# A change to a kernel

A Trainium2 kernel in raw Bass. Each change is traced through the code before it is run; then its result is given, and at the end why.

## The inputs

From the reference program:

~~~python
D_MODEL = 1024
BATCH = 1
SEQ = 512
DEPTH = 1
ATT_HEADS = 8
ATT_HEAD_DIM = 64
IDX_HEADS = 8
IDX_HEAD_DIM = 64
TOPK_MAX = 256
Q_BLOCK = 128
RET_HEADS = 4
RET_HEAD_DIM = 128
RET_CHUNK = 128
ROPE_THETA = 10000.0
ATT_WIDTH = ATT_HEADS * ATT_HEAD_DIM
RET_WIDTH = RET_HEADS * RET_HEAD_DIM
MIX_WIDTH = ATT_WIDTH + RET_WIDTH
IN_SPLITS = (ATT_WIDTH, ATT_WIDTH, ATT_WIDTH, IDX_HEADS * IDX_HEAD_DIM, IDX_HEAD_DIM, IDX_HEADS,
             RET_WIDTH, RET_WIDTH, RET_WIDTH, RET_WIDTH)
IN_WIDTH = sum(IN_SPLITS)
N_GROUPS = 4
EXPERTS_PER_GROUP = 8
N_EXPERTS = N_GROUPS * EXPERTS_PER_GROUP
EXPERT_TOPK = 2
D_EXPERT = 256
N_MOD = 6
EPS = 1e-6
kernel_name = 'hybrid_dsa_retention_hmoe_block'
_drawn_inputs = setup_inputs
def setup_inputs(seed: int = 0) -> dict:
    key = jax.random.key(seed)
    ks = jax.random.split(key, 20)
    f32 = jnp.float32
    nrm = lambda k, shape, s: jax.random.normal(k, shape, f32) * s
    L = DEPTH
    x = jax.random.normal(ks[0], (BATCH, SEQ, D_MODEL), f32)
    c = jax.random.normal(ks[1], (BATCH, D_MODEL), f32)
    positions = (jax.random.randint(ks[2], (BATCH, 1), 0, 1024) + jnp.arange(SEQ)[None, :]).astype(jnp.int32)
    return {
        'x': x,
        'c': c,
        'positions': positions,
        'g_pre_mix': 1.0 + nrm(ks[3], (L, D_MODEL), 0.05),
        'w_ada': nrm(ks[4], (L, D_MODEL, N_MOD * D_MODEL), 0.5 * D_MODEL ** -0.5),
        'b_ada': nrm(ks[5], (L, N_MOD * D_MODEL), 0.02),
        'w_in': nrm(ks[6], (L, D_MODEL, IN_WIDTH), D_MODEL ** -0.5),
        'w_out': nrm(ks[7], (L, MIX_WIDTH, D_MODEL), MIX_WIDTH ** -0.5),
        'g_post_mix': 1.0 + nrm(ks[8], (L, D_MODEL), 0.05),
        'g_pre_ffn': 1.0 + nrm(ks[9], (L, D_MODEL), 0.05),
        'w_group': nrm(ks[10], (L, D_MODEL, N_GROUPS), D_MODEL ** -0.5),
        'b_group': nrm(ks[11], (L, N_GROUPS), 0.01),
        'w_expert': nrm(ks[12], (L, D_MODEL, N_EXPERTS), D_MODEL ** -0.5),
        'b_expert': nrm(ks[13], (L, N_EXPERTS), 0.01),
        'w_gate_exp': nrm(ks[14], (L, N_EXPERTS, D_MODEL, D_EXPERT), D_MODEL ** -0.5),
        'w_up_exp': nrm(ks[15], (L, N_EXPERTS, D_MODEL, D_EXPERT), D_MODEL ** -0.5),
        'w_down_exp': nrm(ks[16], (L, N_EXPERTS, D_EXPERT, D_MODEL), D_EXPERT ** -0.5),
        'g_post_ffn': 1.0 + nrm(ks[17], (L, D_MODEL), 0.05),
    }
def setup_inputs(seed=0):
    import zlib
    import numpy as np
    out = dict(_drawn_inputs(seed))
    spreads = {}
    factors = {'b_group': 3.057, 'b_expert': 2.802, 'g_post_ffn': 3.832}
    for name, (base, spread) in spreads.items():
        noise = np.random.default_rng([zlib.crc32(name.encode()), seed]).standard_normal(out[name].shape)
        drawn = base * np.exp(spread * noise) if base else spread * noise
        out[name] = __import__('jax').numpy.asarray(drawn.astype(out[name].dtype))
    for name, factor in factors.items():
        out[name] = (out[name] * factor).astype(out[name].dtype)
    return out
~~~

## The kernel

This version passes the check below. Parts that the changes do not touch are left out, as marked.

~~~python
from contextlib import ExitStack
import math
import numpy as np
import concourse.bass as bass
from concourse import mybir
P = 128
D = 1024
S = 512
NB = S // P
KD = D // P
HEADS, DH = 8, 64
RHEADS, RDH = 4, 128
TOPK = min(256, S // 4)
NG, EPG = 4, 8
NE = NG * EPG
F = 256
KF = F // P
EPS = 1e-6
NEG = -1.0e30
TAKEN = -3.0e38
IDX_SCALE = (HEADS ** -0.5) * (DH ** -0.5)
ATT_SCALE = DH ** -0.5
MAGIC = 1.5 * 2.0 ** 23
TWO_PI = (6.28125, 0.0019350051879882812, 3.019916050268e-07)
# ... lines 25 to 31 stand in the diff
PAIRED = FIXED + WIDE
UNITS = ([(p, p + 1) for p in range(0, FIXED, 2)] + [(p, p + 1) for p in range(PAIRED, PAIRED + AHEAD, 2)]
         + [(p,) for p in range(FIXED, PAIRED)] + [(p, p + 1) for p in range(PAIRED + AHEAD, NE, 2)])
NU = len(UNITS)
ORDER = [p for places in UNITS for p in places]
POS = {p: n for n, p in enumerate(ORDER)}
UNIT_OF = {p: u for u, places in enumerate(UNITS) for p in places}
SLOT_OF = {p: POS[p] % SLOTS for p in ORDER}
TURN_OF = {p: POS[p] // SLOTS for p in ORDER}
LET_IN = {u: [p for p in ORDER[SLOTS:] if UNIT_OF[ORDER[POS[p] - SLOTS]] == u] for u in range(NU)}
NT = NU + NOV
NOBODY = 8 * S
assert NEARLY <= FIXED and SLOTS <= FIXED
RING = 4
CHUNK = KD * 512
SLOT = KD * F * 2 + KF * D
ALU = mybir.AluOpType
ACT = mybir.ActivationFunctionType
AX = mybir.AxisListType.X
# ... lines 51 to 63 left out
C_ID, C_CAUSAL, C_LT, C_ONES, C_FREQ, C_IOTA = 0, 128, 256, 384, 512, 576
# ... lines 65 to 69 left out
NCONST = C_ZERO + 1
# ... lines 71 to 91 left out
class Plan:
    def __init__(self):
        self.bank, self.before, last = {}, {}, {}
        self.tp, self.sc, self.rope, self.unit, self.scores = {}, {}, {}, {}, 0
        self.v = {}
        def use(name, bank, width=1):
# ... lines 98 to 104 left out
        def score(name, counted=True):
# ... lines 106 to 190 left out
def build(nc, t, out):
    plan = Plan()
    steps = plan.steps
    with ExitStack() as ctx:
        def sb(name, words, dt=F32, parts=P):
            return ctx.enter_context(nc.sbuf_tensor(name, [parts, words], dt))
        def sem(name):
            return ctx.enter_context(nc.semaphore(name))
        psum = ctx.enter_context(nc.psum_tensor("psum", [P, 8 * 512], F32))
        ps = [psum[:, i * 512:(i + 1) * 512] for i in range(8)]
        ring = sb("ring", RING * SLOT)
# ... lines 202 to 209 stand in the diff
        cst = sb("cst", NCONST)
        cosT = sb("cosT", NB * 64)
        sinT = sb("sinT", NB * 64)
        sm = sb("sm", 256)
        rb = sb("rb", 36)
        posi = sb("posi", NB, I32)
        pid_t = sb("pid_t", NT, U32)
        tok_t = sb("tok_t", NT, U32)
        ctl = sb("ctl", NOV + 1 + NE, I32)
        gix = sb("gix", 1, U32)
        six = sb("six", 1, U32)
        x3 = xs[:, :].rearrange("p (b d) -> p b d", b=NB)
        hT3 = hT[:, :].rearrange("p (k t) -> p k t", k=KD)
        ident = cst[:, C_ID:C_ID + P]
        ones = cst[:, C_ONES:C_ONES + P]
# ... lines 225 to 227 left out
        qiT = work[:, 6144:8192].rearrange("p (c t) -> p c t", c=4)
        kiT = work[:, 8192:8704]
        decay = xs[:, 2048:4096].rearrange("p (h t) -> p h t", h=RHEADS)
        xn = work[:, 0:4096].rearrange("p (b d) -> p b d", b=NB)
        accA = work[:, 4096:6144].rearrange("p (m n) -> p m n", m=2)
        ato = work[:, 6144:8192].rearrange("p (b e) -> p b e", b=NB)
        Rsb = work[:, 0:2048].rearrange("p (b e) -> p b e", b=NB)
        def tail(s):
            return ring[:, s * SLOT + CHUNK:(s + 1) * SLOT]
        qrT = tail(0).rearrange("p (c t) -> p c t", c=4)
        krT = tail(1).rearrange("p (c t) -> p c t", c=4)
        vr = tail(2).rearrange("p (b e) -> p b e", b=NB)
        gr = tail(3).rearrange("p (b e) -> p b e", b=NB)
        def chunk(n, cols=512):
# ... lines 242 to 250 stand in the diff
        cc, sc_, cg, cb = cols(0, 8), cols(8, 8), cols(16, 8), cols(24, 16)
        gs1, sh1 = cols(40, 8), cols(48, 8)
        ss1, r1 = cols(56, 4), cols(60, 4)
        posf = cols(64, 4)
# ... lines 255 to 267 left out
        landed = [sem(f"landed{s}") for s in range(RING)]
# ... lines 269 to 272 left out
        half_in = [sem(f"half_in{s}") for s in range(RING)]
# ... lines 274 to 278 left out
        unit_done, tp_done, sc_done, o_done = sem("unit_done"), sem("tp_done"), sem("sc_done"), sem("o_done")
        rope_ab, roped = sem("rope_ab"), sem("roped")
        evac = sem("evac")
# ... lines 282 to 286 left out
        R_ready, ret_ss, ret_sq, ret_ready = sem("R_ready"), sem("ret_ss"), sem("ret_sq"), sem("ret_ready")
# ... lines 288 to 290 left out
        res_ready, res_ss, res_sq = sem("res_ready"), sem("res_ss"), sem("res_sq")
        h2_ready = sem("h2_ready")
        h2_out = [sem("h2_out0"), sem("h2_out1")]
        g_sub, g_exped, d_sub, d_exped = sem("g_sub"), sem("g_exped"), sem("d_sub"), sem("d_exped")
        oh_ready, rank_done, slot_ready, table_done, tok_ready = (
# ... lines 296 to 302 stand in the diff
        xt_mm, xt_ev, ht_mm, ht_ev = sem("xt_mm"), sem("xt_ev"), sem("ht_mm"), sem("ht_ev")
        gu_mm, gu_exp, gu_step, hid_ready = sem("gu_mm"), sem("gu_exp"), sem("gu_step"), sem("hid_ready")
        y_mm, y_evA, y_evV = sem("y_mm"), sem("y_evA"), sem("y_evV")
        y_out = [sem("y_out0"), sem("y_out1")]
# ... lines 307 to 320 left out
        h2_dram = nc.dram_tensor("h2_rows", [S, D], F32, kind="Internal").ap()
        y_dram = nc.dram_tensor("pair_rows", [2 * S, D], F32, kind="Internal").ap()
# ... lines 323 to 336 left out
        def bank(use):
            return ps[plan.bank[use]]
        def read_out(use):
# ... lines 340 to 350 left out
            return {"modA": lambda: (gs_ready, 2),
# ... lines 352 to 358 left out
                    "rank": lambda: (early_ready, 1),
                    "wout": lambda: (mix_n, use[1] + 1)}[kind]()
        def take(pe, use):
            for earlier in plan.before[use]:
                pe.wait_ge(*read_out(earlier))
            return ps[plan.bank[use]]
        def used_up(item):
            kind, what = item
            if kind == "ada":
                return ada_done, what + 1
            if kind == "in":
                return unit_done, plan.unit[("unit", what, NB - 1)] + 1
# ... lines 371 to 377 stand in the diff
        HID = [work[:, 2560 + i * F:2560 + (i + 1) * F] for i in range(2)]
        HT = [work[:, 8192 + i * KF * P:8192 + (i + 1) * KF * P].rearrange("p (i c) -> p i c", i=KF) for i in range(2)]
        XT_BANK, GU_BANK, HT_BANK, Y_BANK = (2, 3), (4, 5), 1, (0, 6, 7)
        YG = [at.rearrange("p (j d) -> p j d", j=2) for at in (work[:, 4 * D:6 * D], work[:, 6 * D:8 * D],
                                                               hT[:, 0:2 * D], hT[:, 2 * D:4 * D])]
        def load_gate_up(sp, e, s, signal):
            w = KD * F
            at = gate_and_up(s)
            sp.dma_start(at[:, 0:w], pick(wg_d, e)).then_inc(signal, 16)
            sp.dma_start(at[:, w:2 * w], pick(wu_d, e)).then_inc(signal, 16)
        def load_down(sp, e, s, signal):
            sp.dma_start(down_rows(s), pick(wd_d, e)).then_inc(signal, 16)
        def pick(ap, e):
            return ap[e, :, :] if isinstance(e, int) else ap[bass.ds(e, 1), :, :].rearrange("a p n -> (a p) n")
        def land(eng, n):
            eng.wait_ge(landed[n % RING], 16 * (n // RING + 1))
        def iT(h, j):
            at = (0, 512, 896, 1152)[j] + (h % 2) * 1280
# ... lines 396 to 398 left out
        def each_overflow(eng, work_on):
            eng.wait_ge(ctl_ready, 1)
            count = eng.value_load(ctl[0:1, NOV:NOV + 1], min_val=0, max_val=NOV)
# ... lines 402 to 404 left out
        RELU = [retbuf[:, i * 512:(i + 1) * 512] for i in range(2)]
        SMX = [xs[:, i * 512:(i + 1) * 512] for i in range(2)]
        PEX = [xs[:, 1024 + i * 512:1536 + i * 512] for i in range(2)]
        PTS = [retbuf[:, 1536 + i * 512:2048 + i * 512] for i in range(2)]
        NH = len(AHEADS)
        MIXN = [work[:, i * D:(i + 1) * D] for i in range(2)]
        H2 = [work[:, i * D:(i + 1) * D] for i in (2, 7)]
        G2 = work[:, 3 * D:4 * D]
        H2T = [work[:, (4 + i) * D:(5 + i) * D].rearrange("p (k t) -> p k t", k=KD) for i in range(2)]
        JUNK = work[:, 6 * D:7 * D]
# ... lines 415 to 421 stand in the diff
        EL, EMAX, ET, EM, O1, EL2, EMAX2, O2 = (rt(512, EPG), rt(544, 1), rt(548, EPG), rt(580, 1), rt(584, EPG),
# ... lines 423 to 449 stand in the diff
            for n, (kind, what) in enumerate(ITEMS):
                s = n % RING
                if n >= RING:
                    sp.wait_ge(*used_up(ITEMS[n - RING]))
                if kind == "ada":
                    cuts = (0, KD // 4, KD // 2, KD) if n == RING - 1 else (0, KD // 2, KD) if n < RING else (0, KD)
# ... lines 456 to 469 left out
            sp.wait_ge(sc_done, plan.sc[("idx",) + IHEADS[-1]] + 1)
            sp.dma_start(w_router[:, :, 0:NG], w_grp).then_inc(router_in, 16)
            sp.dma_start(w_router[:, :, NG:NG + NE], w_exp).then_inc(router_in, 16)
            for e in (0, 3):
                sp.wait_ge(*used_up(LAST_IN[e]))
                load_gate_up(sp, e, e, gu_in[e])
            sp.wait_ge(tp_done, plan.tp[("pt", NH - 1)] + 1)
            sp.wait_ge(it_ready, NB * RHEADS)
            sp.dma_start(x3, t["x"].rearrange("a (b p) d -> (a p) b d", p=P)).then_inc(x_again, 16)
# ... lines 479 to 484 stand in the diff
                load_down(sp, e, e, down_in[e])
            sp.wait_ge(h2_ready, NB)
# ... lines 487 to 492 stand in the diff
                    if place not in named:
                        if len(named) == FIXED:
                            sp.wait_ge(order_ready, 1)
                        named[place] = sp.value_load(ctl[0:1, NOV + 1 + place:NOV + 2 + place], min_val=0,
                                                     max_val=NE - 1)
                    sp.wait_ge(gu_mm, u + 1)
                    load_gate_up(sp, named[place], SLOT_OF[place], gu_in[SLOT_OF[place]])
                for place in LET_IN.get(u - 1, []):
                    sp.wait_ge(y_mm, 2 * u)
                    load_down(sp, named[place], SLOT_OF[place], down_in[SLOT_OF[place]])
            sp.wait_ge(y_mm, 2 * NU)
            def overflow(o):
                sp.wait_ge(ov_go, o + 1)
                e = sp.value_load(ctl[0:1, bass.ds(o, 1)], min_val=0, max_val=NE - 1)
# ... lines 507 to 514 left out
        def _(pe):
# ... lines 516 to 528 left out
            def turn(name, b):
# ... lines 530 to 536 left out
                mm.then_inc(tp_done, 1)
# ... lines 538 to 560 left out
            for b in range(NB):
# ... lines 562 to 564 left out
                for k in range(KD - 2):
                    mm = turn_in(k, b)
                    if b == NB - 1:
                        mm.then_inc(tp_done, 1)
            for k in range(KD - 2, KD):
# ... lines 570 to 572 left out
                mm.then_inc(tp_done, 1)
            def mod(m):
                pe.wait_ge(ada_done, 2 * m + 2)
                for n in range(2):
                    o = take(pe, ("MOD", m, n))
                    pe.matmul(o[:, :], ones, accB[:, n * 512:(n + 1) * 512], start=True, stop=True).then_inc(mod_done, 1)
# ... lines 579 to 602 left out
            def turn_ret(b):
# ... lines 604 to 607 left out
                mm.then_inc(tp_done, 1)
# ... lines 609 to 616 left out
            def att_turn(u):
# ... lines 618 to 622 left out
                mm.then_inc(tp_done, 1)
# ... lines 624 to 634 left out
            def turn_att(b):
# ... lines 636 to 639 left out
                mm.then_inc(tp_done, 1)
# ... lines 641 to 643 left out
            def project():
# ... lines 645 to 659 left out
                def turn_h2(b):
                    pe.wait_ge(h2_ready, b + 1)
                    for q in range(2):
# ... lines 663 to 666 left out
                        mm.then_inc(tp_done, 1)
                def route(b):
                    pe.wait_ge(*brought(("h2", b, 1)))
# ... lines 670 to 683 left out
                for b in range(NB + 1):
# ... lines 685 to 688 left out
                    if b == NB:
                        mod(5)
                        stream(take(pe, ("rank",)), 1)
                    if 1 <= b <= NB:
                        turn_h2(b - 1)
                route(NB - 1)
# ... lines 695 to 703 stand in the diff
                stream(ps[0], 3)
                pe.wait_ge(early_ready, 1)
                o = take(pe, ("early",))
                for n in range(2 * NB):
                    mm = pe.matmul(o[:, 0:FIRST_UNITS], EARLY_IN[:, n, :], EARLY_PAIR[:, :, n], start=(n == 0),
# ... lines 709 to 711 left out
            def late_rows():
                pe.wait_ge(slot_ready, 1)
                o = take(pe, ("table",))
                for n in range(2 * NB):
                    mm = pe.matmul(o[:, 0:2 * NT], IN_ROW[:, n, :], IN_BOTH[:, n, :, :], start=(n == 0),
                                   stop=(n == 2 * NB - 1))
                mm.then_inc(table_done, 1)
            for s in steps:
# ... lines 720 to 734 left out
                    ret_scores(s[1])
                elif s[0] == "reto":
                    ret_values(s[1])
                elif s[0] == "attt":
                    turn_att(s[1])
# ... lines 740 to 750 stand in the diff
            def both(slot):
                return gate_and_up(slot).rearrange("p (m k n) -> p k m n", m=2, k=KD)
            def down_of(slot):
                return down_rows(slot).rearrange("p (i n) -> p i n", i=KF)
            def gate_up(u):
                for place in UNITS[u]:
                    pe.wait_ge(gu_in[SLOT_OF[place]], 32 * (TURN_OF[place] + 1))
# ... lines 758 to 762 left out
                for k in range(KD):
                    for h, place in enumerate(UNITS[u]):
                        rows = slice(h * n, (h + 1) * n)
# ... lines 766 to 776 left out
            def down(u):
                for place in UNITS[u]:
                    pe.wait_ge(down_in[SLOT_OF[place]], 16 * (TURN_OF[place] + 1))
                pe.wait_ge(ht_ev, u + 1)
                r = P // len(UNITS[u])
                for n in range(2):
# ... lines 783 to 786 left out
                    for i in range(KF):
                        for h, place in enumerate(UNITS[u]):
                            rows = slice(h * r, (h + 1) * r)
# ... lines 790 to 804 left out
            def overflow(o):
                pe.wait_ge(ov_x, o * 16 + 16)
                rows = XG[0].rearrange("p (q k) -> p k q", k=KD)
# ... lines 808 to 826 left out
            pe.wait_ge(y_evA, NU)
            pe.wait_ge(y_evV, NU)
            each_overflow(pe, overflow)
        @block.scalar
        def _(act):
# ... lines 832 to 847 left out
            a.activation(r1, ss1, ACT.Sqrt, bias=eps, scale=1.0 / D).then_inc(x_sq, 1)
# ... lines 849 to 851 left out
            def bring(use, dst):
                act.wait_ge(tp_done, plan.tp[use] + 1)
# ... lines 854 to 859 left out
            for k in range(0, KD, 2):
                act.wait_ge(tp_done, k + 1)
# ... lines 862 to 864 left out
            a.activation(sinT[:, :], sinT[:, :], ACT.Sin).then_inc(trig_ready, 1)
            a.activation(cosT[:, :], cosT[:, :], ACT.Sin).then_inc(trig_ready, 1)
            act.dma_start(G1, prow(t["g_post_mix"], D)).then_inc(post_in, 16)
            act.dma_start(S2, prow(t["g_pre_ffn"], D)).then_inc(post_in, 16)
            act.dma_start(rb[:, 0:NG], prow(t["b_group"], NG)).then_inc(post_in, 16)
            act.dma_start(rb[:, NG:NG + NE], prow(t["b_expert"], NE)).then_inc(post_in, 16)
            into = {"qi": qiT, "qr": qrT, "kr": krT, "ka": kaT, "qa": qaT}
            for s in steps:
                if s in plan.v:
                    name, b = s[1:]
                    act.wait_ge(unit_done, plan.unit[s] + 1)
                    a.activation((vr if name == "vr" else va)[:, b, :], bank(s)[:, :], ACT.Copy).then_inc(v_ready, 1)
                elif s[0] == "unit" and s[1] == "gr":
                    act.wait_ge(unit_done, plan.unit[s] + 1)
                    a.activation(gr[:, s[2], :], bank(s)[:, :], ACT.Exp, scale=-1.0).then_inc(g_exp, 1)
# ... lines 880 to 885 left out
                elif s[0] == "idx":
                    b, h = s[1:]
                    i, n = IHEADS.index((b, h)), (b + 1) * P
                    act.wait_ge(sc_done, plan.sc[s] + 1)
                    if i >= 2:
                        act.wait_ge(relu_used, i - 1)
                    a.activation(RELU[i % 2][:, 0:n], bank(s)[:, 0:n], ACT.Relu).then_inc(relu_ready, 1)
                elif s[0] == "att":
# ... lines 894 to 897 left out
                    if u >= 2:
                        act.wait_ge(tp_done, plan.tp[("pt", u - 2)] + 1)
# ... lines 900 to 906 left out
                elif s[0] == "attt":
                    if s[1] == 0:
                        act.wait_ge(unit_done, len(plan.unit))
                    bring(s, hT3[:, 0:4, s[1] * P:(s[1] + 1) * P])
                elif s[0] == "reto":
                    h = s[1]
                    if h == 0:
                        act.wait_ge(sc_done, plan.sc[("att", NH - 1)] + 1)
                        act.dma_start(G2, prow(t["g_post_ffn"], D)).then_inc(g2_in, 16)
                    act.wait_ge(o_done, NH + h + 1)
                    a.activation(Rsb[:, :, h * RDH:(h + 1) * RDH],
                                 bank(s)[:, :].rearrange("p (b e) -> p b e", b=NB), ACT.Copy).then_inc(R_ready, 1)
                elif s[0] == "RETN":
                    act.wait_ge(ret_ss, RHEADS)
# ... lines 921 to 923 left out
                elif s[0] == "OUT":
                    for b in range(NB + 1):
                        if b < NB:
                            w = plan.bank[("wout", b)] * 512
                            act.wait_ge(wout_done, b + 1)
                            a.activation(JUNK, psum[:, w:w + D], ACT.Square, accum_out=ssm[:, b:b + 1]).then_inc(mix_ss, 1)
                            act.wait_ge(mix_ss, b + 1)
                            a.activation(rm[:, b:b + 1], ssm[:, b:b + 1], ACT.Sqrt, bias=eps,
                                         scale=1.0 / D).then_inc(mix_sq, 1)
# ... lines 933 to 937 left out
                        if b < NB:
# ... lines 939 to 941 left out
                            a.activation(r2[:, b:b + 1], ss2[:, b:b + 1], ACT.Sqrt, bias=eps,
                                         scale=1.0 / D).then_inc(res_sq, 1)
# ... lines 944 to 947 left out
            def turned(u):
                if u >= 2:
                    act.wait_ge(gu_mm, u - 1)
                for q in range(2):
                    act.wait_ge(xt_mm, 2 * u + 1 + q)
                    a.activation(XT[u % 2][:, 4 * q:4 * q + 4, :],
                                 ps[XT_BANK[q]][:, :].rearrange("p (k c) -> p k c", k=4), ACT.Copy).then_inc(xt_ev, 1)
            def gated(u):
# ... lines 956 to 958 left out
                a.activation(EG[u % 2], ps[GU_BANK[u % 2]][:, 0:F], ACT.Exp, scale=-1.0).then_inc(gu_exp, 1)
# ... lines 960 to 965 left out
            def downed(u):
# ... lines 967 to 971 left out
                a.activation(YO[u % 2][:, 0:512], ps[Y_BANK[(2 * u) % 3]][:, :], ACT.Identity, bias=zero,
                             scale=row_wt[:, u:u + 1]).then_inc(y_evA, 1)
# ... lines 974 to 983 left out
            def overflow(o):
# ... lines 985 to 990 left out
                a.activation(EG[0], ps[4][:, 0:F], ACT.Exp, scale=-1.0).then_inc(ov_exp, 1)
                act.wait_ge(ov_ht, o + 1)
                a.activation(HT[0].rearrange("p i c -> p (i c)"), ps[HT_BANK][:, 0:KF * P], ACT.Copy).then_inc(ov_htev, 1)
# ... lines 994 to 996 left out
            act.wait_ge(y_out[0], 16 * (NU // 2))
# ... lines 998 to 1001 left out
            rows = y_dram.rearrange("(b p j) d -> b p j d", b=NB, j=2)
            for b in range(NB):
                act.dma_start(YG[b], rows[b]).then_inc(y_back[b], 16)
            for b in range(NB):
# ... lines 1006 to 1008 left out
                a.activation(yr[:, b:b + 1], yss[:, b:b + 1], ACT.Sqrt, bias=eps, scale=1.0 / D).then_inc(y_sq, 1)
        @block.vector
        def _(dve):
            v = nc.vector
            chained = [0]
            def link(ins):
                chained[0] += 1
                ins.then_inc(v_chain, 1)
                dve.wait_ge(v_chain, chained[0])
# ... lines 1018 to 1050 left out
            def angles():
# ... lines 1052 to 1064 left out
                v.tensor_scalar(cosT[:, :], cosT[:, :], math.pi / 2, None, ALU.add).then_inc(ang_ready, 1)
# ... lines 1066 to 1079 left out
            for k in range(1, KD, 2):
                dve.wait_ge(tp_done, k + 1)
# ... lines 1082 to 1084 left out
            def rotate(s):
# ... lines 1086 to 1089 left out
                dve.wait_ge(unit_done, plan.unit[s] + 1)
# ... lines 1091 to 1103 left out
            def mask_of(b):
                at = (None, 0, 256, 640)[b]
# ... lines 1106 to 1119 left out
            def first_best(x, best, marks, least, numbers, n, chosen):
                link(v.tensor_reduce(best.rearrange("p b n -> p (b n)"), x, AX, ALU.max))
# ... lines 1122 to 1124 left out
                link(v.tensor_reduce(least.rearrange("p b n -> p (b n)"), marks, AX, ALU.min))
                link(v.tensor_tensor(chosen, marks, least.to_broadcast([P, NB, n]), ALU.is_equal))
            def routing():
                def numbers(n):
                    return cst[:, C_IOTA:C_IOTA + n].unsqueeze(1).to_broadcast([P, NB, n])
                def flat(x):
                    return x.rearrange("p b n -> p (b n)")
                dve.wait_ge(router_done, NB)
                relay(v.tensor_tensor(LG, bank(("router",))[:, 0:144].rearrange("p (b n) -> p b n", b=NB),
# ... lines 1134 to 1145 stand in the diff
                v.tensor_tensor(flat(DSUB), flat(EMAX2), flat(EMAX), ALU.subtract).then_inc(d_sub, 1)
                for b in range(NB):
                    for oh, o in ((OH1, O1), (OH2, O2)):
                        last = v.tensor_tensor(oh[:, b, :].rearrange("p (g e) -> p g e", g=NG),
                                               SG[:, b, :].unsqueeze(2).to_broadcast([P, NG, EPG]),
                                               o[:, b, :].unsqueeze(1).to_broadcast([P, NG, EPG]), ALU.mult)
                link(last)
                v.tensor_tensor(CUM[:, 0, :], OH1[:, 0, :], OH2[:, 0, :], ALU.add)
                relay(v.tensor_tensor(OH, OH1, OH2, ALU.add), oh_ready, 1)
                for b in range(1, NB):
                    ins = v.tensor_tensor(CUM[:, b, :], CUM[:, b - 1, :], OH[:, b, :], ALU.add)
                    if b < NB - 1:
# ... lines 1158 to 1164 stand in the diff
                                            op0=ALU.is_lt, op1=ALU.mult))
                link(v.tensor_tensor(EARLY_MUL, BOTH[:, :, :, 0:NEARLY],
                                     EARLY_AT.unsqueeze(1).to_broadcast([P, 2, NB, NEARLY]), ALU.mult))
                link(v.tensor_reduce(EARLY_POS, EARLY_MUL.rearrange("p j b e -> p (j b) e"), AX, ALU.add))
                link(v.tensor_scalar(SECOND, EARLY_POS, float(P), None, ALU.is_gt))
                v.tensor_tensor(EARLY_PAIR[:, 1, :].rearrange("p (j b) -> p j b", j=2),
                                SECOND.rearrange("p (j b) -> p j b", j=2),
                                cst[:, C_PAIR:C_PAIR + 2 * NB].rearrange("p (b j) -> p j b", j=2), ALU.mult)
                link(v.scalar_tensor_tensor(out=EARLY_ROW, in0=SECOND, scalar=float(-P), in1=EARLY_POS, op0=ALU.mult,
                                            op1=ALU.add))
                v.tensor_tensor(EARLY_PAIR[:, 0, :].rearrange("p (j b) -> p j b", j=2),
                                cst[:, C_PAIR:C_PAIR + 2 * NB].rearrange("p (b j) -> p j b", j=2),
                                EARLY_PAIR[:, 1, :].rearrange("p (j b) -> p j b", j=2), ALU.subtract)
                v.tensor_tensor(EARLY_IN, EARLY_ROW.unsqueeze(2).to_broadcast([P, 2 * NB, P]),
# ... lines 1179 to 1199 left out
                v.tensor_scalar(ctl[:, NOV + 1:NOV + 1 + NE], WHOLE, float(NE - 1), None, ALU.add).then_inc(order_ready, 1)
# ... lines 1201 to 1247 left out
                v.tensor_tensor(IN_TILE, IN_TILE, cst[:, C_PAIR:C_PAIR + 2 * NB].unsqueeze(2).to_broadcast(
                    [P, 2 * NB, NT]), ALU.mult).then_inc(slot_ready, 1)
# ... lines 1250 to 1254 left out
                v.tensor_copy(ctl[:, NOV:NOV + 1], BINC[:, NE - 1:NE]).then_inc(ctl_ready, 1)
                dve.wait_ge(table_done, 1)
                v.tensor_copy(row_wt, bank(("table",))[:, NT:2 * NT]).then_inc(wt_ready, 1)
# ... lines 1258 to 1261 left out
            for s in steps:
# ... lines 1263 to 1288 left out
                elif s[0] == "att":
# ... lines 1290 to 1292 left out
                    dve.wait_ge(sc_done, plan.sc[s] + 1)
# ... lines 1294 to 1314 left out
                elif s[0] == "ret":
# ... lines 1316 to 1322 left out
                    for j in range(NB):
                        n = S - j * P
                        dve.wait_ge(sc_done, plan.sc[("ret", h, j)] + 1)
                        v.tensor_tensor(iT(h, j), bank(("ret", h, j))[:, 0:n], decay[:, h, 0:n],
                                        ALU.mult).then_inc(it_ready, 1)
                elif s[0] == "reto":
                    h = s[1]
                    if h == 0:
                        dve.wait_ge(roped, len(plan.rope))
# ... lines 1332 to 1371 left out
                elif s[0] == "OUT":
                    for b in range(NB):
# ... lines 1374 to 1382 left out
                        dve.wait_ge(res_sq, b + 1)
                        link(v.reciprocal(ss2[:, b:b + 1], r2[:, b:b + 1]))
                        if b >= 2:
                            dve.wait_ge(tp_done, plan.tp[("h2", b - 2, 1)] + 1)
                            dve.wait_ge(h2_out[b % 2], 16)
# ... lines 1388 to 1392 left out
                    for n in range(2):
                        c = slice(n * 512, (n + 1) * 512)
                        v.tensor_tensor(G2[:, c], bank(("MOD", 5, n))[:, :], G2[:, c], ALU.mult).then_inc(mod_ready, 1)
                    routing()
            def gate(u):
# ... lines 1398 to 1403 left out
                v.tensor_tensor(e, g[:, 0:F], e, ALU.mult).then_inc(gu_step, 1)
                dve.wait_ge(gu_step, 3 * u + 3)
                v.tensor_tensor(HID[u % 2], g[:, F:2 * F], e, ALU.mult).then_inc(hid_ready, 1)
# ... lines 1407 to 1418 left out
            def overflow(o):
# ... lines 1420 to 1424 left out
                v.tensor_tensor(EG[0], ps[4][:, 0:F], EG[0], ALU.mult).then_inc(ov_step, 1)
                dve.wait_ge(ov_step, o * 3 + 3)
                v.tensor_tensor(HID[0], ps[4][:, F:2 * F], EG[0], ALU.mult).then_inc(ov_hid, 1)
# ... lines 1428 to 1430 left out
            dve.wait_ge(y_out[0], 16 * (NU // 2))
# ... lines 1432 to 1454 left out
        def _(pool):
            g = nc.gpsimd
            def rotate(s):
# ... lines 1458 to 1461 left out
                at = 1024 + (r % 2) * 512
                pool.wait_ge(rope_ab, r + 1)
                if r >= 2:
                    pool.wait_ge(tp_done, plan.tp[turns[r - 2]] + 1)
# ... lines 1466 to 1476 left out
            turns = [("turn",) + s[1:] for s in plan.rope]
            g.memset(accB, 0.0).then_inc(accB_clear, 1)
            bias(2)
            for s in steps:
                if s in plan.rope:
# ... lines 1482 to 1484 left out
            for b in range(NB):
                pool.wait_ge(h2_ready, b + 1)
                pool.dma_start(h2_dram[b * P:(b + 1) * P, :], H2[b % 2]).then_inc(h2_out[b % 2], 16)
            pool.wait_ge(h2_out[0], 16 * (NB // 2))
            pool.wait_ge(h2_out[1], 16 * (NB // 2))
# ... lines 1490 to 1514 stand in the diff
            pool.sem_inc(ov_go, 1)
            def overflow(o):
                pool.wait_ge(ov_go, o + 1)
                g.tensor_copy(gix[:, :], tok_t[:, bass.ds(o + NU, 1)]).then_inc(ov_ix, 1)
                g.tensor_copy(six[:, :], pid_t[:, bass.ds(o + NU, 1)]).then_inc(ov_ix, 1)
                g.tensor_copy(over_wt, row_wt[:, bass.ds(o + NU, 1)]).then_inc(ov_ix, 1)
                pool.wait_ge(ov_ix, o * 3 + 3)
                pool.sem_inc(pool_steps, 1)
                g.indirect_dma_start(out=XG[0], out_offset=None, in_=h2_dram,
                                     in_offset=bass.IndirectOffsetOnAxis(ap=gix[:, 0:1], axis=0),
                                     bounds_check=token_bound, oob_is_err=False).then_inc(ov_x, 16)
# ... lines 1526 to 1528 left out
                g.indirect_dma_start(out=y_dram, out_offset=bass.IndirectOffsetOnAxis(ap=six[:, 0:1], axis=0),
                                     in_=YO[0], in_offset=None, bounds_check=pair_bound,
                                     oob_is_err=False).then_inc(ov_out, 16)
# ... lines 1532 to 1537 left out
def kernel(**inputs):
# ... lines 1539 to 1541 left out
    cst, decay = shape_constants()
    given = {name: np.ascontiguousarray(inputs[name]) for name in INPUTS}
    given.update(cst=cst, decay=decay)
# ... lines 1545 to 1552 left out
~~~

## The check

Each version is built for the chip and then run in the instruction-level simulator with its race detector on. The run must end, and the outputs must be finite and agree with the reference within bounds. A version can fail by a data race, a semaphore race, a deadlock, NaN or inf, wrong values, a read of memory that it has not written, or a refusal by the build. The simulator fills memory that was never written with NaN and refuses most reads of bytes that still belong to an earlier tile.

## Change 1, to the kernel above

~~~diff
--- before.py
+++ after.py
@@ -25,7 +25,8 @@
 HALF = P // 2
 NOV = 2 * S // HALF
 FIXED, WIDE = 6, 4
-SLOTS = 5
+SLOTS = 6
+GATHERS = 2
 FIRST_UNITS = 2
 NEARLY = FIRST_UNITS * 2
 AHEAD = 8
@@ -202,8 +203,8 @@
         xs = sb("xs", NB * D)
         hT = sb("hT", KD * S)
         work = sb("work", 4 * 2048 + 512)
-        retbuf = sb("retbuf", 2560)
-        ropebuf = sb("ropebuf", 2048)
+        both_bufs = sb("both_bufs", 2048 + 2560)
+        ropebuf, retbuf = both_bufs[:, 0:2048], both_bufs[:, 2048:4608]
         rows = sb("rows", 4 * D)
         accB, G1, S2, T2 = (rows[:, i * D:(i + 1) * D] for i in range(4))
         score = sb("score", P * (2 + 3 + 4))
@@ -242,9 +243,13 @@
             s = n % RING
             return ring[:, s * SLOT:s * SLOT + KD * cols].rearrange("p (k n) -> p k n", k=KD)
         def gate_and_up(s):
-            return ring[:, s * SLOT:s * SLOT + 2 * KD * F] if s < RING else rows[:, :]
+            if s < RING:
+                return ring[:, s * SLOT:s * SLOT + 2 * KD * F]
+            return rows[:, :] if s == RING else both_bufs[:, 0:2 * KD * F]
         def down_rows(s):
-            return ring[:, s * SLOT + 2 * KD * F:(s + 1) * SLOT] if s < RING else hT[:, KD * S // 2:KD * S // 2 + KF * D]
+            if s < RING:
+                return ring[:, s * SLOT + 2 * KD * F:(s + 1) * SLOT]
+            return hT[:, KD * S // 2:KD * S // 2 + KF * D] if s == RING else work[:, 6 * D:8 * D]
         w_router = work[:, 8192:8192 + KD * (NG + NE)].rearrange("p (k n) -> p k n", k=KD)
         def cols(at, n):
             return sm[:, at:at + n]
@@ -296,7 +301,7 @@
             sem("oh_ready"), sem("rank_done"), sem("slot_ready"), sem("table_done"), sem("tok_ready"))
         early_ready, early_done, early_tok = sem("early_ready"), sem("early_done"), sem("early_tok")
         router_done = sem("router_done")
-        xg_in = [sem(f"xg_in{i}") for i in range(RING)]
+        xg_in = [sem(f"xg_in{i}") for i in range(GATHERS)]
         gu_in = [sem(f"gu_in{i}") for i in range(SLOTS)]
         down_in = [sem(f"down_in{i}") for i in range(SLOTS)]
         router_in = sem("router_in")
@@ -371,7 +376,7 @@
             return wout_done, NB
         def brought(use):
             return evac, plan.tp[use] + 1 - KD
-        XG = [work[:, (4 + i) * D:(5 + i) * D] for i in range(RING)]
+        XG = [work[:, (4 + i) * D:(5 + i) * D] for i in range(GATHERS)]
         XT = [hT[:, i * KD * P:(i + 1) * KD * P].rearrange("p (k c) -> p k c", k=KD) for i in range(2)]
         YO = [work[:, i * D:(i + 1) * D] for i in range(2)]
         EG = [work[:, 2048 + i * F:2048 + (i + 1) * F] for i in range(2)]
@@ -415,7 +420,9 @@
         JUNK2 = work[:, 0:D]
         out_blocks = out.rearrange("a (b p) d -> (a b) p d", p=P)
         def rt(at, n):
-            return retbuf[:, at:at + NB * n].rearrange("p (b n) -> p b n", b=NB)
+            return score[:, at:at + NB * n].rearrange("p (b n) -> p b n", b=NB)
+        def spare(at, n):
+            return retbuf[:, 2048 + at:2048 + at + n]
         LG, GMAX, GSUBV, GEXV, GSUM, GTOP = rt(0, 36), rt(144, 1), rt(152, NG), rt(168, NG), rt(184, 1), rt(188, 1)
         GT, GM, SG = rt(192, NG), rt(208, 1), rt(212, NG)
         OH = rt(256, NE)
@@ -423,27 +430,26 @@
                                                 rt(616, EPG), rt(648, 1), rt(652, EPG))
         DSUB, P2, WT = rt(684, 1), rt(688, 1), rt(692, 1)
         OH1, OH2, RANK = rt(704, NE), rt(832, NE), rt(960, NE)
-        CNT, OV, BINC, BEX = (retbuf[:, 1088:1120], retbuf[:, 1248:1280], retbuf[:, 1280:1312], retbuf[:, 1312:1344])
-        MFL, TMP = rt(1120, NE), rt(1600, NE)
-        KEY, PLACE, ROOM, FIRST = (retbuf[:, 1472 + i * NE:1472 + (i + 1) * NE] for i in range(4))
-        LATE, BIG, SHIFT, ORDV, EXC = (retbuf[:, 2288 + i * NE:2288 + (i + 1) * NE] for i in range(5))
-        TILE, ROW = (retbuf[:, at:at + 2 * NB].rearrange("p (b j) -> p b j", b=NB) for at in (1728, 1736))
-        WHERE = retbuf[:, 1744:1744 + 2 * NB].rearrange("p (b j) -> p b j", b=NB)
-        OVC = retbuf[:, 1760:1760 + NOV * NE].rearrange("p (o e) -> p o e", o=NOV)
-        EO = retbuf[:, 2448:2448 + NOV]
-        BEATS = ropebuf[:, 0:NE * NE].rearrange("p (e f) -> p e f", e=NE)
-        IN_ROW = ropebuf[:, 0:2 * NB * P].rearrange("p (n c) -> p n c", n=2 * NB)
-        IN_BOTH = ropebuf[:, 1024:1024 + 4 * NB * NT].rearrange("p (n w t) -> p n w t", n=2 * NB, w=2)
+        CNT = score[:, 1088:1120]
+        MFL, TMP = (cosT[:, i * P:(i + 1) * P].rearrange("p (b n) -> p b n", b=NB) for i in range(2))
+        KEY, PLACE, ROOM, FIRST = (sinT[:, i * NE:(i + 1) * NE] for i in range(4))
+        LATE, BIG, SHIFT, ORDV, EXC, OV, BINC, BEX = (spare(i * NE, NE) for i in range(8))
+        TILE, ROW, WHERE = (spare(256 + i * 2 * NB, 2 * NB).rearrange("p (b j) -> p b j", b=NB) for i in range(3))
+        EARLY_POS, SECOND, EARLY_ROW = (spare(280 + i * 2 * NB, 2 * NB) for i in range(3))
+        EO = spare(304, NOV)
+        OVC = score[:, 384:384 + NOV * NE].rearrange("p (o e) -> p o e", o=NOV)
+        BEATS = work[:, 0:NE * NE].rearrange("p (e f) -> p e f", e=NE)
+        IN_ROW = work[:, 0:2 * NB * P].rearrange("p (n c) -> p n c", n=2 * NB)
+        IN_BOTH = work[:, 1024:1024 + 4 * NB * NT].rearrange("p (n w t) -> p n w t", n=2 * NB, w=2)
         IN_TILE, IN_WT = IN_BOTH[:, :, 0, :], IN_BOTH[:, :, 1, :]
-        row_wt = retbuf[:, 1408:1408 + NT]
-        CUM = retbuf[:, 1344:1472].rearrange("p (b n) -> p b n", b=NB)
-        BOTH = retbuf[:, 704:960].rearrange("p (j b e) -> p j b e", j=2, b=NB)
-        RANK_AT, EARLY_AT = rt(2464, NEARLY), rt(2480, NEARLY)
-        EARLY_MUL = retbuf[:, 2496:2528].rearrange("p (j b e) -> p j b e", j=2, b=NB)
-        EARLY_POS, SECOND, EARLY_ROW = (retbuf[:, 2528 + i * 2 * NB:2536 + i * 2 * NB] for i in range(3))
-        EARLY_PAIR = retbuf[:, 228:244].rearrange("p (t n) -> p t n", t=2)
-        EARLY_IN = ropebuf[:, 1024:2048].rearrange("p (n c) -> p n c", n=2 * NB)
-        SORTED, WHOLE = (retbuf[:, 1344 + i * NE:1376 + i * NE] for i in range(2))
+        row_wt = sinT[:, 192:192 + NT]
+        CUM = sinT[:, 128:256].rearrange("p (b n) -> p b n", b=NB)
+        BOTH = score[:, 704:960].rearrange("p (j b e) -> p j b e", j=2, b=NB)
+        RANK_AT, EARLY_AT = (spare(at, NB * NEARLY).rearrange("p (b n) -> p b n", b=NB) for at in (320, 336))
+        EARLY_MUL = spare(352, 2 * NB * NEARLY).rearrange("p (j b e) -> p j b e", j=2, b=NB)
+        EARLY_PAIR = score[:, 228:244].rearrange("p (t n) -> p t n", t=2)
+        EARLY_IN = work[:, 1024:2048].rearrange("p (n c) -> p n c", n=2 * NB)
+        SORTED, WHOLE = (sinT[:, 128 + i * NE:128 + (i + 1) * NE] for i in range(2))
         @block.sync
         def _(sp):
             sp.dma_start(cst[:, :], t["cst"]).then_inc(cst_in, 16)
@@ -479,6 +485,8 @@
             sp.wait_ge(ret_ready, NB)
             for e in (0, 3):
                 load_down(sp, e, e, down_in[e])
+            sp.wait_ge(ret_ss, RHEADS)
+            load_gate_up(sp, RING + 1, RING + 1, gu_in[RING + 1])
             for e in (1, 2):
                 sp.wait_ge(*used_up(LAST_IN[e]))
                 load_gate_up(sp, e, e, gu_in[e])
@@ -487,6 +495,10 @@
             sp.wait_ge(mod_done, 8)
             load_gate_up(sp, RING, RING, gu_in[RING])
             load_down(sp, RING, RING, down_in[RING])
+            sp.wait_ge(h2_out[1], 16 * (NB // 2))
+            sp.wait_ge(res_sq, NB)
+            sp.wait_ge(tp_done, plan.tp[("h2", NB - 1, 1)] + 1)
+            load_down(sp, RING + 1, RING + 1, down_in[RING + 1])
             named = {p: p for p in range(FIXED)}
             for u in range(NU + 1):
                 for place in LET_IN.get(u, []):
@@ -695,9 +707,9 @@
                 stream(bank(("rank",)), 6)
                 pe.wait_ge(oh_ready, 1)
                 o = take(pe, ("rank",))
-                pe.matmul(o[:, 0:NB * NE], cst[:, C_LT:C_LT + P], retbuf[:, 256:384], start=True, stop=False)
+                pe.matmul(o[:, 0:NB * NE], cst[:, C_LT:C_LT + P], score[:, 256:384], start=True, stop=False)
                 pe.wait_ge(oh_ready, 2)
-                pe.matmul(o[:, NE:NB * NE], ones, retbuf[:, 1344:1344 + (NB - 1) * NE], start=False, stop=True)
+                pe.matmul(o[:, NE:NB * NE], ones, sinT[:, 128:128 + (NB - 1) * NE], start=False, stop=True)
                 pe.matmul(o[:, NB * NE:(NB + 1) * NE], ones, CUM[:, NB - 1, :], start=True,
                           stop=True).then_inc(rank_done, 1)
                 pe.wait_ge(mix_n, NB)
@@ -740,11 +752,11 @@
                 elif s[0] == "OUT":
                     project()
             def turn_x(u):
-                pe.wait_ge(xg_in[u % RING], 16 * (u // RING + 1))
+                pe.wait_ge(xg_in[u % GATHERS], 16 * (u // GATHERS + 1))
                 for q in range(2):
                     if u >= 1:
                         pe.wait_ge(xt_ev, 2 * u - 1 + q)
-                    v = XG[u % RING].rearrange("p (q k) -> p k q", k=KD)
+                    v = XG[u % GATHERS].rearrange("p (q k) -> p k q", k=KD)
                     for c in range(4):
                         mm = pe.transpose(ps[XT_BANK[q]][:, c * P:(c + 1) * P], v[:, 4 * q + c, :], ident)
                     mm.then_inc(xt_mm, 1)
@@ -1134,12 +1146,12 @@
                                       rb[:, :].unsqueeze(1).to_broadcast([P, NB, NG + NE]), ALU.add), lg_ready, 1)
                 first_best(LG[:, :, 0:NG], GMAX, GT, GM, numbers(NG), NG, SG)
                 v.tensor_tensor(GSUBV, LG[:, :, 0:NG], GMAX.to_broadcast([P, NB, NG]), ALU.subtract).then_inc(g_sub, 1)
-                prod = retbuf[:, 384:512].rearrange("p (b e g) -> p b e g", b=NB, e=EPG)
+                prod = score[:, 384:512].rearrange("p (b e g) -> p b e g", b=NB, e=EPG)
                 for b in range(NB):
                     last = v.tensor_tensor(prod[:, b, :, :], LG[:, b, NG:].rearrange("p (g e) -> p e g", g=NG),
                                            SG[:, b, :].unsqueeze(1).to_broadcast([P, EPG, NG]), ALU.mult)
                 link(last)
-                link(v.tensor_reduce(flat(EL), retbuf[:, 384:512].rearrange("p (q g) -> p q g", g=NG), AX, ALU.add))
+                link(v.tensor_reduce(flat(EL), score[:, 384:512].rearrange("p (q g) -> p q g", g=NG), AX, ALU.add))
                 first_best(EL, EMAX, ET, EM, numbers(EPG), EPG, O1)
                 link(v.scalar_tensor_tensor(out=EL2, in0=O1, scalar=NEG, in1=EL, op0=ALU.mult, op1=ALU.add))
                 first_best(EL2, EMAX2, ET, EM, numbers(EPG), EPG, O2)
@@ -1158,7 +1170,7 @@
                         link(ins)
                 ins.then_inc(oh_ready, 1)
                 dve.wait_ge(rank_done, 1)
-                link(v.tensor_copy(retbuf[:, 960:1120], bank(("rank",))[:, 0:(NB + 1) * NE]))
+                link(v.tensor_copy(score[:, 960:1120], bank(("rank",))[:, 0:(NB + 1) * NE]))
                 link(v.tensor_tensor(RANK_AT, RANK[:, :, 0:NEARLY],
                                      cst[:, C_FIX:C_FIX + NEARLY].unsqueeze(1).to_broadcast([P, NB, NEARLY]), ALU.add))
                 link(v.scalar_tensor_tensor(out=EARLY_AT, in0=RANK[:, :, 0:NEARLY], scalar=float(HALF), in1=RANK_AT,
@@ -1490,25 +1502,25 @@
             pool.wait_ge(early_tok, 1)
             token_bound, pair_bound = g.to_reg(S - 1), g.to_reg(2 * S - 1)
             def gather(u):
-                if u >= RING:
-                    pool.wait_ge(xt_mm, 2 * (u - RING) + 2)
-                    pool.wait_ge(xg_in[u % RING], 16 * (u // RING))
-                g.indirect_dma_start(out=XG[u % RING], out_offset=None, in_=h2_dram,
+                if u >= GATHERS:
+                    pool.wait_ge(xt_mm, 2 * (u - GATHERS) + 2)
+                    pool.wait_ge(xg_in[u % GATHERS], 16 * (u // GATHERS))
+                g.indirect_dma_start(out=XG[u % GATHERS], out_offset=None, in_=h2_dram,
                                      in_offset=bass.IndirectOffsetOnAxis(ap=tok_t[:, u:u + 1], axis=0),
-                                     bounds_check=token_bound, oob_is_err=False).then_inc(xg_in[u % RING], 16)
+                                     bounds_check=token_bound, oob_is_err=False).then_inc(xg_in[u % GATHERS], 16)
             def scatter(u):
                 pool.wait_ge(y_evA, u + 1)
                 pool.wait_ge(y_evV, u + 1)
                 g.indirect_dma_start(out=y_dram, out_offset=bass.IndirectOffsetOnAxis(ap=pid_t[:, u:u + 1], axis=0),
                                      in_=YO[u % 2], in_offset=None, bounds_check=pair_bound,
                                      oob_is_err=False).then_inc(y_out[u % 2], 16)
-            for u in range(RING):
+            for u in range(GATHERS + 1):
                 if u == FIRST_UNITS:
                     pool.wait_ge(tok_ready, 1)
                 gather(u)
             for u in range(NU):
-                if u + RING < NU:
-                    gather(u + RING)
+                if u + GATHERS + 1 < NU:
+                    gather(u + GATHERS + 1)
                 scatter(u)
             pool.wait_ge(y_out[0], 16 * (NU // 2))
             pool.wait_ge(y_out[1], 16 * (NU // 2))
~~~

### Trace

1. The hunks, in the diff's order.
 - SLOTS goes from 5 to 6; GATHERS=2 is new.
 - `retbuf` and `ropebuf` become halves of `both_bufs`, 4608 words.
 - `gate_and_up(5)` is `both_bufs[:, 0:4096]`; `down_rows(5)` is `work[:, 6*D:8*D]`.
 - `xg_in` and `XG` shrink to 2 entries; `gu_in` and `down_in` grow to 6.
 - Routing scratch moves to `score`, `cosT`, `sinT`, `work[0:2048]` and `spare` (retbuf words 2048 to 2559).
 - SP gains two loads for slot 5 with their waits.
 - PE and DVE operands are renamed to the moved places; `turn_x`, `gather` and the Pool loop use GATHERS.

2. Sizes and legality. SLOT = 4096+2048 words, so slot 5 needs 4096 gate/up words and 2048 down words, which both new places give. `both_bufs` is 2048+2560 words, the old sum. Semaphores lose two and gain two. The moved operands are still plain SBUF operands of PE, DVE, ACT, Pool or DMA. `SLOTS <= FIXED` holds with 6 <= 6.

3. Slot numbering. UNITS has 3 + 4 + 4 + 7 = 18 units, so NT = 18+16 = 34. ORDER starts 0 to 5, in slots 0 to 5, turn 0. First loads: 0 and 3, then 5's gate/up, then 1 and 2, then 4, all by fixed number. Was place 5 loaded by `LET_IN` before, and is it now loaded twice? `ORDER[SLOTS:]` now starts at the seventh entry, place 10, so place 5 is loaded once. Place 10 takes slot 0 at turn 1 after `gu_mm` reaches 1, and its down rows after `y_mm` reaches 2. Unit 2 takes places 4 and 5 and waits 32 on `gu_in[5]` and 16 on `down_in[5]`: two loads and one load. The next user of slot 5 has place 15 (index 11), let in after unit 2. The last entry, index 31, has slot 1, turn 5. Counts agree.

4. Slot 5's gate/up against `ropebuf` and `retbuf`. Who still uses words 0 to 4095? In the printed lines: RELU (0 to 1023) and PTS (1536 to 2559) in retbuf, the rotation buffers, and, by its 2560-word span, iT. The load follows `ret_ready` at NB and `ret_ss` at RHEADS. ACT copies retention head h to Rsb only after `o_done` reaches NH+h+1, so PE has finished the attention and retention value products by the last R_ready. Attention reads PTS before that on PE, and matmuls complete in program order. DVE waits `roped` at `len(plan.rope)` at the first `reto`. The bodies that raise `ret_ss` are left out; its name and the RETN wait on it place it after R_ready. The rotation readers are closed by the PE turns feeding those products.

5. Who still writes retbuf words below 2048 after that load? Every printed routing name has moved: `score`, `sinT`, `cosT`, `work`, or `spare` at retbuf 2048 and up. Spare ranges: eight by 32 to 255, TILE/ROW/WHERE to 279, EARLY_POS/SECOND/EARLY_ROW to 303, EO to 319, RANK_AT and EARLY_AT to 351, EARLY_MUL to 383. Below 512, without overlap, and outside the slot's weights.

6. `score` is 1152 words. Masks fill 0 to 1151 for attention on DVE, before OUT. New names run LG 0 to 143, ..., EARLY_PAIR 228 to 243, OH 256 to 383, prod 384 to 511, EL 512 on, WT to 695, BOTH 704 to 959, RANK and CNT to 1119. The copy of 160 words to 960:1120 fits RANK plus CNT. OVC now occupies 384 to 895, over P2, WT, OH1 and half of OH2; formerly it had words of its own. Is OVC written while these are needed? IN_WT and IN_TILE are complete at `slot_ready`. The last overflow lines, 1250 to 1254, stand between that and the `ctl_ready` copy; they are left out, and a placement of OVC there makes the old contents dead. PE reads only OH (256 to 383) and EARLY_PAIR, outside OVC. No printed line contradicts this, though the exact place of the OVC write stays unseen.

7. `sinT` and `cosT` are 256 words each. MFL and TMP fill cosT; KEY to FIRST are sinT 0 to 127, CUM 128 to 255, SORTED/WHOLE 128 to 191, row_wt 192 to 225. The old words had CUM under SORTED, WHOLE and row_wt in the same way, 1344 to 1471. The rank matmul reads `sinT[:, 128:224]`, the first three CUM blocks, after `oh_ready` 2. Rotations on DVE read the tables earlier.

8. `work[0:2048]` was MIXN. BEATS and IN_ROW take 0 to 1023, EARLY_IN 1024 to 2047, IN_BOTH 1024 to 1567. Routing follows the router's results, which need every h2 block and so every MIXN read. YO has these same words: can ACT write YO[0] while PE reads IN_ROW? `scale=row_wt[:, u:u + 1]` needs the DVE copy that waits `table_done`, and `table_done` sits on the last IN_ROW/IN_BOTH matmul. DVE's half of YO comes later in its program than that wait. EARLY_IN under IN_BOTH has the old overlap, both shifted together. EG and HID start at 2048, clear.

9. `work[6D:8D]`: JUNK, H2[1] and formerly XG[2] and XG[3]. The load waits `h2_out[1]` at 32, so the stores of blocks 1 and 3 have fully landed; `res_sq` at NB, after ACT's squares; and `tp_done` for the last h2 turn. The full DMA count is what the Trainium skill on DMA requires for landing, and 2×16 is complete here. DVE's H2 writes precede the turns. YG[1] reuses the words only after `y_out`, hence after all down products.

10. Do the new SP waits block anything upstream? PE's h2 turns, the Pool stores and ACT's squares need ring items and `w_router`, issued earlier. The gate/up load before places 1 and 2 waits `ret_ss`, not dependent on those loads. No cycle.

11. Gathers. Start: u=0, 1 at once; u=2 waits `tok_ready`, then `xt_mm` 2 and `xg_in[0]` 16. Loop u=0: gather(3) waits `xt_mm` 4, then scatter(0). Middle u=7: gather(10) waits `xt_mm` 18, turn_x(8); scatter(7). Last gather at u=14: unit 17 waits `xt_mm` 32, turn_x(15). Could turn_x(u+1) need scatter(u)? It needs gather(u+1), issued two trips earlier, and the evacuation of turn u. YO reuse makes downed(u+2) need scatter(u); downed(u+1) needs scatter(u-1), already issued. The PE schedule is partly left out, but turn u+1 cannot follow down(u+2). No wait closes on itself. PE waits 16*(u//2+1), and the next increment is behind that turn's `xt_mm`, so no foreign count can satisfy it.

12. XG[0] and XG[1] lie on H2T, 4D to 6D; gathers wait `early_tok`, after the router's reads. Overflow reuses XG[0] after the `y_out` waits.

13. Weighing: nothing traced reaches a failure. The riskiest new accesses are OVC over BOTH, in unseen lines, and slot 5's weights over the rotation buffers, closed by `sp.wait_ge(ret_ss, RHEADS)`. The forecast is a pass, with the remaining doubt in the omitted lines.

Verdict before the run: it passes the check (chance of passing: 77 in 100).

### Result

The version passed the check. It also gave the right result on a Trainium2 chip.

## Why change 1 passed

A near version failed with a data race:

~~~text
RaceCondition: Single-core race (core 0)
WRITE(work) without proper synchronization with prior op READ(work) which is PE instruction #865, but this WRITE is only synchronized with PE instructions through #863. The current op is SDMA packets on HWDGE queue of SP (qSPDynamicHW) engines 0,1,2,3,4,5,6,7,8,9,10,11,12,13,14,15 (#51 on engine 0).
Prior Instruction I-1942 :  PE Matmult wait:S[evac]>=69 out=[dt.float32@psum_set+1024:[[4096, 128], [1, 128]]] in=[dt.float32@cst_set:[[751, 128], [1, 128]], dt.float32@work_set+7168:[[8704, 128], [8, 128]]] start_tensor_calc=True stop_tensor_calc=True is_transpose=True tile_size=(128, 128) tile_position=(0, 0) 
[cut]
~~~

From that version to this one:

~~~diff
--- before.py
+++ after.py
@@ -498,4 +498,5 @@
             sp.wait_ge(h2_out[1], 16 * (NB // 2))
             sp.wait_ge(res_sq, NB)
+            sp.wait_ge(tp_done, plan.tp[("h2", NB - 1, 1)] + 1)
             load_down(sp, RING + 1, RING + 1, down_in[RING + 1])
             named = {p: p for p in range(FIXED)}
~~~

The place most easily broken is slot 5's down load: `down_rows(5)` is `work[:, 6 * D:8 * D]`, words 6144 to 8191, and `H2[1]` is words 7168 to 8191. Block 3 there has two independent readers after `h2_ready`: Pool's store to `h2_dram` and PE's turn. `h2_out[1]` at 32 proves that both stores landed; `res_sq` at NB covers ACT's squares into `JUNK`. Neither says that PE has read the last block. `sp.wait_ge(tp_done, plan.tp[("h2", NB - 1, 1)] + 1)` does.

The near version lacks only that line. Its message names the pair: a WRITE of `work` from SP's queue against PE #865, an `is_transpose` Matmult reading `work_set+7168`, step 8, with PE known only through #863. The block is likely 3, since DVE's `tp_done` wait for `b - 2` already puts block 1's turn ahead of the second store.

The deciding rule comes from the code and the message: a wait on one reader of a buffer does not order another, independent reader. The Trainium skill on TensorE says that matmuls complete in program order, so the count on the last turn covers the earlier ones. The near version on a chip: not run.

The trace in hindsight. Step 9 decided it: it listed the owners of `work[6D:8D]` from OUT on (`qiT` and `ato`, earlier on the same words, it left unnamed) and gave each its wait, including `tp_done` "for the last h2 turn". Recounted: 18 units, NT 34, `h2_out[1]` 32, gather waits 2, 4, 18 and 32, spare words to 383.

Steps 4, 6, 8 and 11 rest partly on left-out lines: who raises `ret_ss`, where `OVC` is written, ACT's wait for `row_wt`, and the PE schedule. The pass settles these for the simulator's run, the `OVC` overlap included, and the chip gave the right result. Step 13 named `OVC` and the rotation buffers as riskiest and left out step 9's wait, the one that the near version shows to be needed.

To carry over. When a load is placed over a buffer that several engines read independently, list every reader and find a wait for each; here the DMA store's completion did not cover PE's transposes of the same words.
